# A change to a kernel

A Trainium2 kernel in Tile. Each change is traced through the code before it is run; then its result is given, and at the end why.

## The inputs

From the reference program:

~~~python
D_MODEL = 1024
BATCH = 1
SEQ = 2048
DEPTH = 1
DEC_BATCH = 8
DEC_SEQ = 8
PAST_LEN = 16384
PAGE_SIZE = 128
D_MIX = 2 * D_MODEL
W_POOL = D_MIX // 2
W_LRU = D_MIX - W_POOL
POOL_WINDOWS = (2, 4, 8, 16)
N_POOL_GROUPS = 4
POOL_GROUP = W_POOL // N_POOL_GROUPS
POOL_BUF = 15
LRU_HEADS = 8
LRU_HEAD_DIM = W_LRU // LRU_HEADS
CONV_WIDTH = 4
CONV_BUF = CONV_WIDTH - 1
LRU_C = 8.0
NORM_EPS = 1e-6
D_IN = 2 * W_POOL + 2 * W_LRU
kernel_name = "hymba_pool_rglru_decoder_step"
_drawn_inputs = setup_inputs
def setup_inputs(seed: int = 0) -> dict:
    key = jax.random.key(seed)
    ks = jax.random.split(key, 20)
    f32 = jnp.float32
    a0 = jax.random.uniform(ks[15], (DEPTH, W_LRU), f32, 0.9, 0.999)
    a_base = a0 ** (1.0 / LRU_C)
    return {
        "x_prompt": jax.random.normal(ks[0], (BATCH, SEQ, D_MODEL), f32),
        "x_sample": jax.random.normal(ks[1], (DEC_BATCH, DEC_SEQ, D_MODEL), f32),
        "state_pool": jax.random.normal(ks[2], (DEPTH, DEC_BATCH, POOL_BUF, W_POOL), f32),
        "state_conv": jax.random.normal(ks[3], (DEPTH, DEC_BATCH, CONV_BUF, W_LRU), f32),
        "state_lru": 0.5 * jax.random.normal(ks[4], (DEPTH, DEC_BATCH, W_LRU), f32),
        "norm_pre": 1.0 + 0.1 * jax.random.normal(ks[5], (DEPTH, D_MODEL), f32),
        "norm_post": 1.0 + 0.1 * jax.random.normal(ks[6], (DEPTH, D_MODEL), f32),
        "w_in": jax.random.normal(ks[7], (DEPTH, D_MODEL, D_IN), f32) * D_MODEL ** -0.5,
        "pool_w": jax.random.normal(ks[8], (DEPTH, N_POOL_GROUPS, POOL_GROUP, POOL_GROUP), f32) * POOL_GROUP ** -0.5,
        "pool_scale": 1.0 + 0.1 * jax.random.normal(ks[9], (DEPTH, W_POOL), f32),
        "conv_w": jax.random.normal(ks[10], (DEPTH, CONV_WIDTH, W_LRU), f32) * CONV_WIDTH ** -0.5,
        "conv_b": 0.02 * jax.random.normal(ks[11], (DEPTH, W_LRU), f32),
        "lru_wa": jax.random.normal(ks[12], (DEPTH, LRU_HEADS, LRU_HEAD_DIM, LRU_HEAD_DIM), f32) * LRU_HEAD_DIM ** -0.5,
        "lru_ba": 0.02 * jax.random.normal(ks[13], (DEPTH, W_LRU), f32),
        "lru_wx": jax.random.normal(ks[14], (DEPTH, LRU_HEADS, LRU_HEAD_DIM, LRU_HEAD_DIM), f32) * LRU_HEAD_DIM ** -0.5,
        "lru_bx": 0.02 * jax.random.normal(ks[16], (DEPTH, W_LRU), f32),
        "lru_lam": jnp.log(a_base) - jnp.log1p(-a_base),
        "w_out": jax.random.normal(ks[17], (DEPTH, D_MIX, D_MODEL), f32) * D_MIX ** -0.5,
    }
def setup_inputs(seed=0):
    import zlib
    import numpy as np
    out = dict(_drawn_inputs(seed))
    spreads = {}
    factors = {'lru_ba': 8.0, 'lru_bx': 7.673}
    for name, (base, spread) in spreads.items():
        noise = np.random.default_rng([zlib.crc32(name.encode()), seed]).standard_normal(out[name].shape)
        drawn = base * np.exp(spread * noise) if base else spread * noise
        out[name] = __import__('jax').numpy.asarray(drawn.astype(out[name].dtype))
    for name, factor in factors.items():
        out[name] = (out[name] * factor).astype(out[name].dtype)
    return out
~~~

## The kernel

This version passes the check below. Parts that the changes do not touch are left out, as marked.

~~~python
import math
from contextlib import ExitStack
import numpy as np
import concourse.bass as bass
import concourse.tile as tile
from concourse import mybir
from concourse._compat import with_exitstack
F32 = mybir.dt.float32
F32R = mybir.dt.float32r
I32 = mybir.dt.int32
AF = mybir.ActivationFunctionType
ALU = mybir.AluOpType
P = 128
D = 1024
KT = D // P
T_P = 2048
N_S, S_S = 8, 8
T_ALL = T_P + N_S * S_S
CW = 426
CHUNKS = [(s, min(s + CW, T_ALL)) for s in range(0, T_ALL, CW)]
NCH = len(CHUNKS)
LAST = NCH - 1
XO = 16
XR = [(s - (XO if e == T_ALL else 0), e) for s, e in CHUNKS]
assert all(b - a <= CW for a, b in XR)
PW = T_P - CHUNKS[LAST][0]
PB = 15
CB = 3
SP_ST = PB + S_S
SC_ST = CB + S_S
W_LRU_LAST = PW + N_S * SC_ST
TW = max(PB + CW, W_LRU_LAST, 512)
EW = max(PB + CW, PB + PW + N_S * SP_ST, 512)
NG = 4
WINDOWS = (2, 4, 8, 16)
NH = 8
NBLK = 16
EPS = 1e-6
LOG2E = 1.4426950408889634
LN2_HI = 0.693359375
LN2_LO = -2.12194440e-4
ROUND = 12582912.0
PIECE = 512
C_SCALE, C_CW, C_CB, C_BA, C_BX, C_LAM, C_NP = 0, 8, 40, 48, 56, 64, 72
N_PAR = 80
WIN_LATE = (3,)
T3, T1, T2, T4 = range(4)
PER_SLOT = KT * CW // (2 * PIECE)
N_PAIR = T_P // (2 * P)
LATE = 544
R01_AT = 3
R_AT = 7
N_TT = (T_ALL + P - 1) // P
@with_exitstack
def hymba_kernel(
    ctx: ExitStack,
    tc: tile.TileContext,
    xt: bass.AP,
    x: bass.AP,
    w_in: bass.AP,
    w_pt: bass.AP,
    pool_w: bass.AP,
    lru_w: bass.AP,
    w_out: bass.AP,
    par: bass.AP,
    norm_post: bass.AP,
    st_pool: bass.AP,
    st_conv: bass.AP,
    st_lru: bass.AP,
    y: bass.AP,
    o_pool: bass.AP,
    o_conv: bass.AP,
    o_lru: bass.AP,
):
    nc = tc.nc
    sb = ctx.enter_context(tc.tile_pool(name="sb", bufs=1))
    ps = ctx.enter_context(tc.tile_pool(name="ps", bufs=4, space=bass.MemoryType.PSUM))
    def t_tile(name, dtype=F32):
        return sb.tile([P, TW], dtype, tag="t", bufs=T_BUFS, name=name)
    def e_tile(name):
        return sb.tile([P, EW], F32, tag="e", bufs=E_BUFS, name=name)
    def raw_tile(name):
        return sb.tile([P, 512], F32, tag="raw", bufs=RAW_BUFS, name=name)
    def half_tile(name, dtype=F32R):
        return sb.tile([P, 2, 4 * P], dtype, tag="whl", bufs=8, name=name)
    def z_psum(name):
        return ps.tile([P, 512], F32, tag="z", bufs=4, name=name)
    def s_psum(name):
        return ps.tile([P, 512], F32, tag="s", bufs=4, name=name)
    def split(hi, lo, src, hi_eng, lo_eng):
        if hi_eng is nc.scalar:
            hi_eng.copy(out=hi, in_=src)
        else:
            hi_eng.tensor_copy(out=hi, in_=src)
        lo_eng.tensor_tensor(out=lo, in0=src, in1=hi.bitcast(F32), op=ALU.subtract)
    nc.scalar.preload_act_table_set("natural_log_exp_and_others")
    parT = sb.tile([P, N_PAR], F32, name="parT")
    def col(base, i):
        return parT[:, base + i:base + i + 1]
    ones = sb.tile([P, P], F32, name="ones")
    nc.vector.memset(ones, 1.0)
    epsT = sb.tile([P, 2], F32, name="epsT")
    nc.vector.memset(epsT[:, 0:1], EPS)
    nc.vector.memset(epsT[:, 1:2], -1.0)
    epsT, neg1 = epsT[:, 0:1], epsT[:, 1:2]
    ident = sb.tile([P, P], F32, name="ident")
    nc.gpsimd.memset(ident, 1.0)
    nc.gpsimd.affine_select(out=ident, in_=ident, pattern=[[-1, P]], compare_op=ALU.is_equal, fill=0.0,
                            base=0, channel_multiplier=1)
    rcnt = sb.tile([P, PB], F32, name="rcnt")
    for i in range(PB):
        nc.gpsimd.memset(rcnt[:, i:i + 1], 1.0 / (i + 1))
    lam4 = sb.tile([P, NH], F32, name="lam4")
    def softplus4():
        lam = parT[:, C_LAM:C_LAM + NH]
        V = nc.vector
        s8 = sb.tile([P, 6, NH], F32, name="s8")
        n8 = sb.tile([P, NH], I32, name="n8")
        z, n, r, q, e, m = (s8[:, i, :] for i in range(6))
        V.tensor_scalar(out=m, in0=lam, scalar1=-1.0, scalar2=0.0, op0=ALU.mult, op1=ALU.max)
        V.scalar_tensor_tensor(out=z, in0=lam, scalar=-1.0, in1=lam, op0=ALU.mult, op1=ALU.max)
        V.tensor_scalar(out=n, in0=z, scalar1=LOG2E, scalar2=126.0, op0=ALU.mult, op1=ALU.min)
        V.tensor_scalar(out=n, in0=n, scalar1=ROUND, scalar2=-ROUND, op0=ALU.add, op1=ALU.add)
        V.scalar_tensor_tensor(out=r, in0=n, scalar=LN2_HI, in1=z, op0=ALU.mult, op1=ALU.subtract)
        V.scalar_tensor_tensor(out=r, in0=n, scalar=LN2_LO, in1=r, op0=ALU.mult, op1=ALU.add)
        V.tensor_scalar(out=r, in0=r, scalar1=-1.0, scalar2=None, op0=ALU.max)
        V.tensor_scalar(out=q, in0=r, scalar1=1.0 / math.factorial(8), scalar2=None, op0=ALU.mult)
        for i in range(7, 0, -1):
            V.scalar_tensor_tensor(out=q, in0=q, scalar=1.0 / math.factorial(i), in1=r, op0=ALU.add, op1=ALU.mult)
        V.tensor_scalar(out=n, in0=n, scalar1=-1.0, scalar2=127.0, op0=ALU.mult, op1=ALU.add)
        V.tensor_copy(out=n8, in_=n)
        V.tensor_scalar(out=n8, in0=n8, scalar1=23, scalar2=None, op0=ALU.logical_shift_left)
        V.scalar_tensor_tensor(out=e, in0=q, scalar=1.0, in1=n8.bitcast(F32), op0=ALU.add, op1=ALU.mult)
        V.tensor_scalar(out=q, in0=e, scalar1=2.0, scalar2=None, op0=ALU.add)
        V.reciprocal(out=q, in_=q)
        V.tensor_tensor(out=e, in0=e, in1=q, op=ALU.mult)
        V.tensor_tensor(out=r, in0=e, in1=e, op=ALU.mult)
        V.tensor_scalar(out=q, in0=r, scalar1=1.0 / 15, scalar2=None, op0=ALU.mult)
        for i in range(6, 0, -1):
            V.scalar_tensor_tensor(out=q, in0=q, scalar=1.0 / (2 * i + 1), in1=r, op0=ALU.add, op1=ALU.mult)
        V.scalar_tensor_tensor(out=q, in0=q, scalar=1.0, in1=e, op0=ALU.add, op1=ALU.mult)
        V.scalar_tensor_tensor(out=q, in0=q, scalar=2.0, in1=m, op0=ALU.mult, op1=ALU.add)
        V.tensor_scalar(out=lam4, in0=q, scalar1=4.0, scalar2=None, op0=ALU.mult)
    mixed = tc.dram_tile([P, NBLK, T_ALL], F32, name="mixed")
    def load_w(blk):
        t = []
        for h in range(2):
            r = raw_tile(f"wr{blk}_{h}")
            nc.sync.dma_start(out=r, in_=w_in[blk, :, 512 * h:512 * (h + 1)])
            t.append(half_tile(f"w{blk}_{h}"))
            split(t[h][:, 0, :], t[h][:, 1, :], r, nc.scalar, nc.gpsimd)
        return t
    def load_small(src, n, name):
        r = raw_tile(name + "r")
        nc.sync.dma_start(out=r[:, :n], in_=src)
        return split_small(r, n, name)
    def split_small(r, n, name):
        t = sb.tile([P, 2, 512], F32R, tag="sw", bufs=1, name=name)
        split(t[:, 0, :n], t[:, 1, :n], r[:, :n], nc.scalar, nc.gpsimd)
        return t
    wtd = tc.dram_tile([P, 4, KT, PIECE], F32, name="wtd")
    s2d = tc.dram_tile([P, N_PAIR, 2, PIECE], F32, name="s2d")
    def tp_tile(name):
        return sb.tile([P, 512], F32, tag="tp", bufs=4, name=name)
    def half_slot(name, dtype):
        return sb.tile([P, KT * CW], dtype, tag="xn", bufs=2 * NCH, name=name)
    xn = [None] * NCH
    xraw = [None] * NCH
    def load_x(c, k0, k1):
        lo, hi = XR[c]
        W = hi - lo
        if xraw[c] is None:
            xraw[c] = half_slot(f"xr{c}", F32)
        dst = xraw[c][:, k0 * W:k1 * W].rearrange("p (k t) -> p k t", t=W)
        return nc.sync.dma_start(out=dst, in_=xt[:, k0:k1, lo:hi])
    def x_part(c, k):
        lo, hi = XR[c]
        W = hi - lo
        if xraw[c] is not None:
            return xraw[c][:, k * W:(k + 1) * W]
        t = raw_tile(f"x{c}_{k}")[:, :W]
        nc.sync.dma_start(out=t, in_=xt[:, k, lo:hi])
        return t
    tok = sb.tile([P, 3, N_TT], F32, name="tok")
    nc.vector.memset(tok, 1.0)
    tok_box = {}
    def load_tok(i, slot):
        lo, hi = i * P, min((i + 1) * P, T_ALL)
        t = tok_box[i] = slot[:hi - lo, i % 3 * D:(i % 3 + 1) * D]
        nc.sync.dma_start(out=t, in_=x[lo:hi, :])
    def tok_square(i):
        t = tok_box[i]
        nc.scalar.activation(out=t, in_=t, func=AF.Square, accum_out=tok[:t.shape[0], 0, i:i + 1])
    def tok_rsqrt(i0, i1):
        V = nc.vector
        ms, u, r = (tok[:, i, i0:i1] for i in range(3))
        V.tensor_scalar(out=ms, in0=ms, scalar1=1.0 / D, scalar2=EPS, op0=ALU.mult, op1=ALU.add)
        nc.scalar.activation(out=r, in_=ms, func=AF.Ln)
        nc.scalar.activation(out=r, in_=r, func=AF.Exp, scale=-0.5)
        V.tensor_tensor(out=u, in0=ms, in1=r, op=ALU.mult)
        V.scalar_tensor_tensor(out=u, in0=u, scalar=-0.5, in1=r, op0=ALU.mult, op1=ALU.mult)
        V.scalar_tensor_tensor(out=r, in0=u, scalar=1.5, in1=r, op0=ALU.add, op1=ALU.mult)
    diags = {}
    def r_parts(c):
        lo, hi = XR[c]
        for i in range(lo // P, (hi - 1) // P + 1):
            n = min(P, T_ALL - i * P)
            yield i, n, max(lo, i * P), min(hi, i * P + n)
    def r_diag(c):
        lo = XR[c][0]
        dg = diags[c] = tp_tile(f"dg{c}")
        for i, n, a, b in r_parts(c):
            nc.scalar.activation(out=dg[:n, a - lo:b - lo], in_=ident[:n, a - i * P:b - i * P], func=AF.Copy,
                                 scale=tok[:n, 2, i:i + 1])
    def r_rows(c):
        lo, hi = XR[c]
        R = s_psum(f"r{c}")[:, :hi - lo]
        for i, n, a, b in r_parts(c):
            nc.tensor.matmul(R[:, a - lo:b - lo], lhsT=ones[:n, :], rhs=diags[c][:n, a - lo:b - lo],
                             start=True, stop=True)
        return R
    def normalise(c, r, lo_engs, squares={}):
        W = XR[c][1] - XR[c][0]
        if xn[c] is None:
            xn[c] = half_slot(f"xh{c}", F32R), half_slot(f"xl{c}", F32R)
        los = []
        def lo():
            if los:
                p, src = los.pop(0)
                lo_part(c, p, src, lo_engs[p.start // W * len(lo_engs) // KT])
        for k in range(KT):
            src = x_part(c, k)
            last = nc.vector.scalar_tensor_tensor(
                out=src, in0=src, scalar=col(C_NP, k), in1=r, op0=ALU.mult, op1=ALU.mult)
            n = 1 if xraw[c] is None or (c == 1 and k < 2) else 2
            if n == 1 or k % 2:
                k0 = k + 1 - n
                if n == 2:
                    src = xraw[c][:, k0 * W:(k + 1) * W]
                p = slice(k0 * W, (k + 1) * W)
                nc.scalar.copy(out=xn[c][0][:, p], in_=src)
                for j in squares.get(k, ()):
                    tok_square(j)
                lo()
                los.append((p, src))
        lo()
        return last
    def lo_part(c, p, src, eng):
        eng.tensor_tensor(out=xn[c][1][:, p], in0=src, in1=xn[c][0][:, p].bitcast(F32), op=ALU.subtract)
    def w_k(w, k):
        if len(w) == 2:
            return (w[k // 4][:, i, (k % 4) * P:(k % 4 + 1) * P] for i in range(2))
        o = k % 2 * 256 + w[4] * P
        return (w[k // 2][:, i, o:o + P] for i in range(2))
    def z_k(out, w, c, k, ext=False):
        W = XR[c][1] - XR[c][0]
        o = 0 if ext or c < LAST else XO
        wh, wl = w_k(w, k)
        xh, xl = (xn[c][i][:, k * W + o:(k + 1) * W] for i in range(2))
        nc.tensor.matmul(out, lhsT=wh, rhs=xh, start=(k == 0), stop=False)
        nc.tensor.matmul(out, lhsT=wh, rhs=xl, start=False, stop=False)
        nc.tensor.matmul(out, lhsT=wl, rhs=xh, start=False, stop=(k == KT - 1))
    def z_matmul(w, c, name, ext=False):
        lo, hi = XR[c] if ext else CHUNKS[c]
        out = z_psum(name)[:, :hi - lo]
        for k in range(KT):
            z_k(out, w, c, k, ext)
        return out
    def mm3(out, terms):
        n = len(terms)
        for i, (wh, wl, ah, al) in enumerate(terms):
            nc.tensor.matmul(out, lhsT=wh, rhs=ah, start=(i == 0), stop=False)
            nc.tensor.matmul(out, lhsT=wh, rhs=al, start=False, stop=False)
            nc.tensor.matmul(out, lhsT=wl, rhs=ah, start=False, stop=(i == n - 1))
    def seq8(ap, base, stride, off, n):
        return ap[:, base:base + N_S * stride].rearrange("p (s t) -> p s t", t=stride)[:, :, off:off + n]
    def hist_tile(name):
        return sb.tile([P, 16], F32, tag="hist", bufs=4, name=name)
    def pool_evac(blk, j, c, Z, hist, rs):
        E = e_tile(f"e{blk}_{c}")
        W = CHUNKS[c][1] - CHUNKS[c][0]
        if c == 0:
            nc.gpsimd.memset(E[:, 0:PB], 0.0)
        elif hist is not None:
            nc.gpsimd.tensor_copy(out=E[:, 0:PB], in_=hist[:, :PB])
        if rs is not None:
            nc.vector.tensor_tensor(out=E[:, PB:PB + W], in0=Z, in1=rs, op=ALU.mult)
        elif c < LAST:
            nc.scalar.copy(out=E[:, PB:PB + W], in_=Z)
        else:
            if hist is None:
                nc.scalar.copy(out=E[:, 0:PB + PW], in_=Z[:, XO - PB:XO + PW])
                Z = Z[:, XO:]
            else:
                nc.scalar.copy(out=E[:, PB:PB + PW], in_=Z[:, :PW])
            nc.scalar.copy(
                out=seq8(E, PB + PW, SP_ST, PB, S_S),
                in_=Z[:, PW:].rearrange("p (s t) -> p s t", t=S_S),
            )
            sp = sb.tile([P, N_S, PB], F32, tag="sp", bufs=2, name=f"sp{blk}")
            nc.sync.dma_start(out=sp, in_=st_pool[blk])
            nc.gpsimd.tensor_copy(out=seq8(E, PB + PW, SP_ST, 0, PB), in_=sp)
        nh = None
        if c < (LAST if blk < 2 else LAST - 1):
            nh = hist_tile(f"hp{blk}_{c}")
            nc.gpsimd.tensor_copy(out=nh[:, :PB], in_=E[:, CW:CW + PB])
        return E, nh
    def pool_window(blk, g, c, E):
        w = WINDOWS[g]
        L = PB + CW if c < LAST else PB + PW + N_S * SP_ST
        src, sh = E, 1
        cur = None
        while sh < w:
            dst = (t_tile if g == 0 and c < LAST else e_tile)(f"s{blk}_{c}_{sh}")
            last = 2 * sh == w
            first = PB if last else 2 * sh - 1
            nc.vector.tensor_tensor(
                out=dst[:, first:L], in0=src[:, first:L], in1=src[:, first - sh:L - sh], op=ALU.add
            )
            src, sh = dst, 2 * sh
        S = src
        d = t_tile(f"d{blk}_{c}")
        W = CHUNKS[c][1] - CHUNKS[c][0]
        if c < LAST:
            nc.vector.scalar_tensor_tensor(
                out=d[:, :W], in0=S[:, PB:PB + W], scalar=1.0 / w, in1=E[:, PB:PB + W],
                op0=ALU.mult, op1=ALU.subtract)
        else:
            nc.vector.scalar_tensor_tensor(
                out=d[:, :PW], in0=S[:, PB:PB + PW], scalar=1.0 / w, in1=E[:, PB:PB + PW],
                op0=ALU.mult, op1=ALU.subtract)
            nc.vector.scalar_tensor_tensor(
                out=d[:, PW:W].rearrange("p (s t) -> p s t", t=S_S),
                in0=seq8(S, PB + PW, SP_ST, PB, S_S), scalar=1.0 / w,
                in1=seq8(E, PB + PW, SP_ST, PB, S_S), op0=ALU.mult, op1=ALU.subtract)
            op = sb.tile([P, N_S + 1, PB], F32, tag="op", bufs=1, name=f"op{blk}")
            nc.gpsimd.tensor_copy(out=op[:, 0, :], in_=E[:, PW:PW + PB])
            nc.gpsimd.tensor_copy(out=op[:, 1:, :], in_=seq8(E, PB + PW, SP_ST, S_S, PB))
            nc.sync.dma_start(out=o_pool[blk], in_=op)
        if c == 0:
            f = t_tile(f"df{blk}")
            nc.vector.tensor_tensor(out=f[:, :w - 1], in0=S[:, PB:PB + w - 1], in1=rcnt[:, :w - 1], op=ALU.mult)
            nc.vector.tensor_tensor(out=d[:, :w - 1], in0=f[:, :w - 1], in1=E[:, PB:PB + w - 1], op=ALU.subtract)
        if g and c < LAST:
            return d[:, :W]
        dh = t_tile(f"dh{blk}_{c}", F32R)
        dl = t_tile(f"dl{blk}_{c}", F32R)
        split(dh[:, :W], dl[:, :W], d[:, :W], nc.scalar, nc.gpsimd)
        return dh[:, :W], dl[:, :W]
    stores = []
    def pool_mm(g, c, ds, sgs, pw):
        Ys = []
        for j in range(2):
            Y = s_psum(f"y{2 * g + j}_{c}")[:, :CHUNKS[c][1] - CHUNKS[c][0]]
            mm3(Y, [
                (pw[:, 0, 256 * k + P * j:256 * k + P * (j + 1)], pw[:, 1, 256 * k + P * j:256 * k + P * (j + 1)],
                 ds[k][0], ds[k][1]) for k in range(2)])
            Ys.append(Y)
        return Ys
    def pool_out(g, c, sgs, Ys):
        lo, hi = CHUNKS[c]
        for j in range(2):
            blk = 2 * g + j
            nc.vector.scalar_tensor_tensor(
                out=sgs[j], in0=Ys[j], scalar=col(C_SCALE, blk), in1=sgs[j], op0=ALU.mult, op1=ALU.mult)
            stores.append(nc.sync.dma_start(out=mixed[:, blk, lo:hi], in_=sgs[j]))
    def load_pw(g):
        return load_small(pool_w[g], 512, f"pw{g}")
    def fold_load(g, q):
        r = raw_tile(f"wt{g}_{q}")
        nc.sync.dma_start(out=r, in_=w_pt[g, q])
        h = sb.tile([P, EW], F32R, tag="e", bufs=E_BUFS, name=f"wth{g}_{q}")[:, :512]
        l = sb.tile([P, 512], F32R, tag="raw", bufs=RAW_BUFS, name=f"wtl{g}_{q}")
        split(h, l, r, nc.scalar, nc.gpsimd)
        return h, l
    def fold_mm(g, q, hr, pw):
        F = s_psum(f"f{g}_{q}")
        for kk in range(2):
            o = [256 * i + P * kk for i in range(2)]
            mm3(F[:, 256 * kk:256 * (kk + 1)], [
                (hr[0][:, o[i]:o[i] + P], hr[1][:, o[i]:o[i] + P],
                 pw[:, 0, 256 * i:256 * (i + 1)], pw[:, 1, 256 * i:256 * (i + 1)]) for i in range(2)])
        t = wA[q]
        split(t[:, 0, :], t[:, 1, :], F, nc.scalar, nc.vector)
    def fold_q(g, q, pw):
        fold_mm(g, q, fold_load(g, q), pw)
# ... lines 387 to 393 left out
            def sub(j, o, a, b):
                nc.vector.tensor_tensor(out=o, in0=a, in1=b, op=ALU.subtract)
                nc.sync.dma_start(out=wtd[:, j, k, :], in_=o)
# ... lines 397 to 404 left out
    def load_in(t, blk):
        for h in range(2):
            r = raw_tile(f"wr{blk}_{h}")
            nc.sync.dma_start(out=r, in_=w_in[blk, :, 512 * h:512 * (h + 1)])
            split(t[h][:, 0, :], t[h][:, 1, :], r, nc.scalar, nc.gpsimd)
    def pool_direct(g, c, ds, sgs):
        lo, hi = CHUNKS[c]
        for j in range(2):
            blk = 2 * g + j
            nc.vector.scalar_tensor_tensor(
                out=sgs[j], in0=ds[j], scalar=col(C_SCALE, blk), in1=sgs[j], op0=ALU.mult, op1=ALU.mult)
            stores.append(nc.sync.dma_start(out=mixed[:, blk, lo:hi], in_=sgs[j]))
    def pool_tail(g, c, ds, sgs, pw):
        pool_out(g, c, sgs, pool_mm(g, c, ds, sgs, pw))
    def conv_stage(b, c, U, hist):
        W = CHUNKS[c][1] - CHUNKS[c][0]
        E = e_tile(f"u{b}_{c}")
        n = W if c < LAST else W_LRU_LAST
        if c < LAST:
            nc.scalar.copy(out=E[:, CB:CB + W], in_=U)
        else:
            nc.scalar.copy(out=E[:, CB:CB + PW], in_=U[:, :PW])
            nc.scalar.copy(
                out=seq8(E, CB + PW, SC_ST, CB, S_S),
                in_=U[:, PW:].rearrange("p (s t) -> p s t", t=S_S),
# ... lines 430 to 437 left out
        nc.scalar.activation(
            out=xs, in_=U if c < LAST else E[:, CB:CB + n], func=AF.Identity,
            scale=col(C_CW + 8 * CB, b), bias=col(C_CB, b))
        for k in range(CB):
            nc.vector.scalar_tensor_tensor(
                out=xs, in0=E[:, k:k + n], scalar=col(C_CW + 8 * k, b), in1=xs, op0=ALU.mult, op1=ALU.add)
        nh = None
        if c < LAST:
            nh = hist_tile(f"hu{b}_{c}")
            nc.gpsimd.tensor_copy(out=nh[:, :CB], in_=E[:, CW:CW + CB])
        else:
            nc.gpsimd.tensor_copy(out=oc[:, b, 0:CB], in_=E[:, PW:PW + CB])
# ... lines 450 to 452 left out
    def conv_split(b, c, xs):
        n = xs.shape[-1]
        xh = t_tile(f"xh{b}_{c}", F32R)[:, :n]
        xl = t_tile(f"xl{b}_{c}", F32R)[:, :n]
        split(xh, xl, xs, nc.scalar, nc.gpsimd)
        return xh, xl
    def gate_matmuls(b, c, xh, xl):
        lw = lws[:, :, 256 * (b % 2):256 * (b % 2) + 256]
        n = xh.shape[-1]
        R = s_psum(f"r{b}_{c}")[:, :n]
        I = s_psum(f"i{b}_{c}")[:, :n]
        mm3(R, [(lw[:, 0, 0:P], lw[:, 1, 0:P], xh, xl)])
        mm3(I, [(lw[:, 0, P:2 * P], lw[:, 1, P:2 * P], xh, xl)])
        return R, I
    def lru_gates(b, c, xs, R, I):
        n = xs.shape[-1]
        rv = half_tile(f"rv{b}_{c}", F32)
        r, v = rv[:, 0, :n], rv[:, 1, :n]
        gi = t_tile(f"tg{b}_{c}")[:, :n]
        nc.scalar.activation(out=r, in_=R, func=AF.Sigmoid, bias=col(C_BA, b))
        nc.scalar.activation(out=gi, in_=I, func=AF.Sigmoid, bias=col(C_BX, b))
        nc.scalar.activation(out=r, in_=r, func=AF.Tanh, scale=lam4[:, b:b + 1])
        nc.scalar.activation(out=v, in_=r, func=AF.Identity, bias=ones[:, 0:1])
        nc.gpsimd.tensor_tensor(out=gi, in0=gi, in1=xs, op=ALU.mult)
        return r, gi, v
    def lru_scan(b, c, r, gi, v, prev_h):
        nc.vector.scalar_tensor_tensor(out=r, in0=r, scalar=2.0, in1=v, op0=ALU.mult, op1=ALU.mult)
        if c == 0:
            nc.vector.memset(r[:, 0:1], 1.0)
        nc.vector.scalar_tensor_tensor(out=gi, in0=r, scalar=1e-6, in1=gi, op0=ALU.max, op1=ALU.mult)
        nc.scalar.activation(out=v, in_=v, func=AF.Identity, scale=2.0, bias=neg1)
        if c == LAST:
            nc.vector.memset(seq8(v, PW, SC_ST, CB - 1, 1), 0.0)
            nc.vector.tensor_copy(out=seq8(gi, PW, SC_ST, CB - 1, 1), in_=stl[:, b].rearrange("p (s t) -> p s t", t=1))
        h = r
        nc.vector.tensor_tensor_scan(
            out=h, data0=v, data1=gi, initial=0.0 if c == 0 else prev_h, op0=ALU.mult, op1=ALU.add)
        nh = None
        if c < LAST:
            nh = hist_tile(f"hh{b}_{c}")[:, 0:1]
            nc.gpsimd.tensor_copy(out=nh, in_=h[:, CW - 1:CW])
        return h, nh
    def lru_out(b, c, h, sg):
        lo, hi = CHUNKS[c]
        W = hi - lo
        if c < LAST:
            nc.gpsimd.tensor_tensor(out=sg, in0=sg, in1=h, op=ALU.mult)
        else:
            nc.gpsimd.tensor_copy(out=ol[:, b, 0:1], in_=h[:, PW - 1:PW])
            nc.gpsimd.tensor_copy(
                out=ol[:, b, 1:].rearrange("p (s t) -> p s t", t=1), in_=seq8(h, PW, SC_ST, SC_ST - 1, 1))
            nc.gpsimd.tensor_tensor(out=sg[:, :PW], in0=sg[:, :PW], in1=h[:, :PW], op=ALU.mult)
            s3 = sg[:, PW:W].rearrange("p (s t) -> p s t", t=S_S)
            nc.gpsimd.tensor_tensor(out=s3, in0=s3, in1=seq8(h, PW, SC_ST, CB, S_S), op=ALU.mult)
    def lru_store(s):
        b, c = STEPS[s]
        lo, hi = CHUNKS[c]
        nc.sync.dma_start(out=mixed[:, 8 + b, lo:hi], in_=S[s]["sg"])
    V, G, A = nc.vector, nc.gpsimd, nc.scalar
    WST = {0: 0, 1: 1, 8: 2}
    wst = half_slot("wst", F32)
    w9r = [raw_tile(f"w9r{h}") for h in range(2)]
    wt = {b: [half_tile(f"w{b}_{h}") for h in range(2)] for b in (0, 1, 8, 9)}
    wA, wB = wt[0] + wt[1], wt[8] + wt[9]
    def stage_w(b, h0, h1):
        o = 1024 * WST[b]
        nc.sync.dma_start(out=wst[:, o + 512 * h0:o + 512 * h1], in_=w_in[b, :, 512 * h0:512 * h1])
    def w_src(b, h):
        return wst[:, 1024 * WST[b] + 512 * h:1024 * WST[b] + 512 * (h + 1)] if b in WST else w9r[h]
    def w_hi(b, h, eng):
        (eng.copy if eng is A else eng.tensor_copy)(out=wt[b][h][:, 0, :], in_=w_src(b, h))
    def w_lo(b, h, eng):
        eng.tensor_tensor(out=wt[b][h][:, 1, :], in0=w_src(b, h), in1=wt[b][h][:, 0, :].bitcast(F32), op=ALU.subtract)
    xg = [None] * KT
    def x_g(k):
        xg[k] = t_tile(f"x0g{k}")[:, :CW]
        V.tensor_scalar(out=xg[k], in0=x_part(0, k), scalar1=col(C_NP, k), scalar2=None, op0=ALU.mult)
    def x_hi(k):
        A.copy(out=xn[0][0][:, k * CW:(k + 1) * CW], in_=xg[k])
    def x_lo(k, eng):
        p = slice(k * CW, (k + 1) * CW)
        eng.tensor_tensor(out=xn[0][1][:, p], in0=xg[k], in1=xn[0][0][:, p].bitcast(F32), op=ALU.subtract)
    xn[0] = half_slot("xh0", F32R), half_slot("xl0", F32R)
    slots = [half_slot(f"tok{i}", F32) for i in range(3)]
    r0 = sb.tile([P, LATE], F32, tag="late", bufs=1, name="r0")[:, :CW]
    Z0 = [z_psum(n)[:, :CW] for n in ("v0_0", "v1_0", "g0_0", "g1_0")]
    prevE0, ds0 = [None, None], []
    with tc.manual_schedule():
        nc.sync.dma_start(out=parT, in_=par)
        load_x(0, 0, 1)
        stage_w(0, 0, 1)
        load_x(0, 1, 2)
        load_x(0, 2, 4)
        stage_w(1, 0, 1)
        stage_w(0, 1, 2)
        load_x(0, 4, 6)
        stage_w(1, 1, 2)
        load_x(0, 6, 8)
        stage_w(8, 0, 2)
        for i in range(3):
            load_tok(i, slots[0])
        for h in range(2):
            nc.sync.dma_start(out=w9r[h], in_=w_in[9, :, 512 * h:512 * (h + 1)])
        load_tok(3, slots[1])
        load_x(1, 0, 4)
        for i in range(4, 7):
            load_tok(i, slots[i // 3])
        load_x(1, 4, 8)
        pw0r = raw_tile("pw0r")
        nc.sync.dma_start(out=pw0r, in_=pool_w[0])
        load_x(2, 0, 8)
        x_g(0)
        x_hi(0)
        w_hi(0, 0, A)
        x_lo(0, V)
        w_lo(0, 0, V)
        x_g(1)
        x_hi(1)
        x_lo(1, G)
        w_hi(1, 0, V)
        w_lo(1, 0, G)
        x_g(2)
        x_hi(2)
        x_g(3)
        x_hi(3)
        x_lo(2, V)
        w_hi(0, 1, A)
        x_lo(3, G)
        w_lo(0, 1, V)
        x_g(4)
        x_hi(4)
        x_g(5)
        x_hi(5)
        x_lo(4, V)
        x_g(6)
        x_hi(6)
        x_lo(5, G)
        w_hi(1, 1, V)
        w_lo(1, 1, G)
        x_g(7)
        x_hi(7)
        x_lo(6, V)
        x_lo(7, V)
        for h in range(2):
            w_hi(8, h, A)
            w_lo(8, h, G)
        for i in range(3):
            tok_square(i)
        for h in range(2):
            w_hi(9, h, A)
            w_lo(9, h, G)
        for i in range(3, 7):
            tok_square(i)
        for i in range(7, 9):
            load_tok(i, slots[2])
        load_x(3, 0, KT)
        lag = 4
        for k in range(KT + lag):
            if k < KT:
                z_k(Z0[0], wt[0], 0, k)
            if k >= lag:
                z_k(Z0[1], wt[1], 0, k - lag)
        for i in range(9, 12):
            load_tok(i, slots[1])
        tok_rsqrt(0, 7)
        for k in range(KT):
            z_k(Z0[2], wt[8], 0, k)
        r_diag(1)
        r_diag(0)
        for k in range(KT):
            if k == R01_AT:
                r1, R0 = r_rows(1), r_rows(0)
                A.copy(out=r0, in_=R0)
            z_k(Z0[3], wt[9], 0, k)
        normalise(1, r1, [V], {3: (7,), 5: (8,), 7: (9,)})
        Es, sgs0 = [], []
        for j in range(2):
            E, prevE0[j] = pool_evac(j, j, 0, Z0[j], None, r0)
            Es.append(E)
        tok_rsqrt(7, 10)
        r_diag(2)
        for i in range(10, 12):
            tok_square(i)
        for i in range(12, 15):
            load_tok(i, slots[2])
        pw0 = split_small(pw0r, 512, "pw0")
        for j in range(2):
            sg = t_tile(f"sg{j}_0")[:, :CW]
            V.tensor_tensor(out=sg, in0=Z0[2 + j], in1=r0, op=ALU.mult)
            sgs0.append(sg)
        for j in range(2):
            ds0.append(pool_window(j, 0, 0, Es[j]))
        pend = (0, 0, ds0, sgs0, pw0)
        todo_silu = [(sg, sg) for sg in sgs0]
        prev = prevE0
        LO_ENGS = {2: [V], 3: [V, G, V, G], 4: [V, G]}
        for c in range(1, NCH):
            n = c + 1 if c < LAST else None
            W = CHUNKS[c][1] - CHUNKS[c][0]
            Z = [(s_psum if c == 1 else z_psum)(f"v{j}_{c}")[:, :W] for j in range(2)]
            E, ds, sgs = [None, None], [], []
            def evac(j):
                E[j], prev[j] = pool_evac(j, j, c, Z[j], prev[j], None)
            def gate(j):
                Zg = z_psum(f"g{j}_{c}")[:, :W]
                for k in range(KT):
                    z_k(Zg, wt[8 + j], c, k)
                sgs.append(t_tile(f"sg{j}_{c}")[:, :W])
                return sgs[j], Zg
            def silus():
                for sg, Zg in todo_silu:
                    A.activation(out=sg, in_=Zg, func=AF.Silu)
            if c == 1:
                for k in range(KT):
                    for j in range(2):
                        z_k(Z[j], wt[j], c, k)
                r = r_rows(n)
                for j in range(2):
                    evac(j)
                Zg = [gate(0)]
            else:
                for k in range(KT):
                    z_k(Z[0], wt[0], c, k)
                    if k == R_AT and n:
                        r = r_rows(n)
                evac(0)
                silus()
                if n and c not in WIN_LATE:
                    ds.append(pool_window(0, 0, c, E[0]))
                for k in range(KT):
                    z_k(Z[1], wt[1], c, k)
                evac(1)
            Ys = pool_mm(*pend)
            if c > 1:
                Zg = [gate(0)]
            if n:
                last = normalise(n, r, LO_ENGS[n], {1: (12,), 3: (13,), 5: (14,)} if c == 1 else {})
            if c == 1:
                for i in range(15, 17):
                    load_tok(i, slots[2])
                    tok_square(i)
                tok_rsqrt(10, 17)
                r_diag(3)
                silus()
            while len(ds) < 2:
                ds.append(pool_window(len(ds), 0, c, E[len(ds)]))
            pool_out(0, c - 1, pend[3], Ys)
            if c == LAST:
                Ys = pool_mm(0, c, ds, sgs, pw0)
                pw = load_pw(1)
                hr = [fold_load(1, 0)]
            Zg.append(gate(1))
            todo_silu = Zg
            if c == 2:
                r_diag(4)
                normalise(0, r0, [G])
            if c == LAST:
                silus()
                fold_mm(1, 0, hr[0], pw)
                pool_out(0, c, sgs, Ys)
            pend = (0, c, ds, sgs, pw0)
    for q in range(1, 4):
        fold_q(1, q, pw)
    for j in range(2):
        load_in(wB[2 * j:2 * j + 2], 10 + j)
    combos = w_combos()
    for g in range(1, NG):
        prevE = [None, None]
        for c in range(NCH):
            with tc.issue_after(stores[-1].ins):
                for _ in range(3):
                    next(combos, None)
            W = CHUNKS[c][1] - CHUNKS[c][0]
            ds, sgs = [], []
            def values():
                for j in range(2):
                    blk = 2 * g + j
                    Z = z_matmul(wA[2 * j:2 * j + 2] if c == LAST else wA + [j], c, f"v{blk}_{c}", c == LAST)
                    if c == LAST and g + 1 == NG:
                        wv.append(load_w(16 + 8 * j))
                    E, prevE[j] = pool_evac(blk, j, c, Z, prevE[j], None)
                    ds.append(pool_window(blk, g, c, E))
            def gate_blocks():
                for j in range(2):
                    blk = 2 * g + j
                    Z = z_matmul(wB[2 * j:2 * j + 2], c, f"g{blk}_{c}")
                    if c == LAST and g + 1 < NG:
                        load_in(wB[2 * j:2 * j + 2], blk + 10)
                    sg = t_tile(f"sg{blk}_{c}")[:, :W]
                    nc.scalar.activation(out=sg, in_=Z, func=AF.Silu)
                    sgs.append(sg)
            if c == 0 and g > 1:
                pool_tail(*pend)
                pw = load_pw(g)
                gate_blocks()
                for q in range(4):
                    fold_q(g, q, pw)
                values()
            else:
                wv = []
                values()
                if c == LAST - 1:
                    for j in range(2):
                        load_in(wA[2 * j:2 * j + 2], 2 * g + j)
                gate_blocks()
            if c < LAST:
                pool_direct(g, c, ds, sgs)
            pend = (g, c, ds, sgs, pw)
    wu, wgl = wv
    late = sb.tile([P, LATE], F32, tag="late", bufs=1, name="late")
# ... lines 763 to 766 left out
    with tc.issue_after(stores[-1].ins):
        nc.sync.dma_start(out=stc, in_=st_conv)
        nc.sync.dma_start(out=stl, in_=st_lru)
    with tc.issue_after(last.ins):
        softplus4()
    TILES = [(s, min(s + P, T_ALL)) for s in range(0, T_ALL, P)]
    SHORT = len(TILES) - 1
    def w_job(blk, h, box):
        def load():
            r = raw_tile(f"wr{blk}_{h}")
            nc.sync.dma_start(out=r, in_=w_in[blk, :, 512 * h:512 * (h + 1)])
            return r
        def work(r, lo_eng):
            t = half_tile(f"w{blk}_{h}")
            box.setdefault(blk, []).append(t)
            split(t[:, 0, :], t[:, 1, :], r, nc.scalar, lo_eng)
        return load, work
    def gate_w_job(b):
        def load():
            r = raw_tile(f"lw{b}")[:, :256]
            nc.sync.dma_start(out=r, in_=lru_w[b])
            return r
        def work(r, lo_eng):
            o = 256 * (b % 2)
            split(lws[:, 0, o:o + 256], lws[:, 1, o:o + 256], r, nc.scalar, lo_eng)
        return load, work
# ... lines 793 to 805 left out
    def run_jobs(js, engs):
        rs = [j[0]() for j in js]
        for i, (j, r) in enumerate(zip(js, rs)):
            j[1](r, engs[i % len(engs)])
    wslots, acc_t = {}, []
    def region(r, k, i):
        p = r * KT + k
        if p // PER_SLOT not in wslots:
            wslots[p // PER_SLOT] = half_slot(f"ws{p // PER_SLOT}", F32R)
        o = (p % PER_SLOT * 2 + i) * PIECE
        return wslots[p // PER_SLOT][:, o:o + PIECE]
    W_SRC = {"b11": (0, 0), "b21": (1, 0), "b22": (1, 1)}
# ... lines 818 to 828 left out
    def w_split(r, k, src, lo_eng=None):
        split(region(r, k, 0), region(r, k, 1), src, nc.scalar, lo_eng or nc.vector)
    def load_region(r, j, k0, k1, lo_eng=None):
        for k in range(k0, k1):
            w_split(r, k, w_load(j, k), lo_eng)
    def acc(i):
        while len(acc_t) <= i:
# ... lines 836 to 841 left out
            else:
                acc_t.append(t_tile(f"ac{j}")[:, :PIECE])
        return acc_t[i]
    ACC_SLOT = KT * CW // PIECE
    acc_slot = [None]
    def stage(name, e):
        return (raw_tile, tp_tile)[e](name)
    def load_a(i, q, e):
        lo, hi = TILES[i]
        r = stage(f"a{i}_{q}_{e}", e)
        b0 = 8 * q + 4 * e
        nc.sync.dma_start(out=r.rearrange("p (b t) -> p b t", t=P), in_=mixed[:, b0:b0 + 4, lo:hi])
        return r
    def fg_tile(name, dtype=F32R):
        return sb.tile([P, 2, 512], dtype, tag="fg", bufs=1, name=name)
    def split_a(name, src, lo_eng=None, tile_fn=None):
        t = (tile_fn or half_tile)(name)
        split(t[:, 0, :], t[:, 1, :], src, nc.scalar, lo_eng or nc.vector)
        return t
    def tt(out, a, b, op=ALU.subtract, eng=None):
        (eng or nc.vector).tensor_tensor(out=out, in0=a, in1=b, op=op)
    def product(bank, a, r, start, stop, c0=0, c1=PIECE):
        for k in range(KT):
            ah, al = (a[k // 4][:, i, (k % 4) * P:(k % 4 + 1) * P] for i in range(2))
            wh, wl = (region(r, k, i)[:, c0:c1] for i in range(2))
            out = bank[:, c0:c1]
            nc.tensor.matmul(out, lhsT=ah, rhs=wh, start=start and k == 0, stop=False)
            nc.tensor.matmul(out, lhsT=ah, rhs=wl, start=False, stop=False)
            nc.tensor.matmul(out, lhsT=al, rhs=wh, start=False, stop=stop and k == KT - 1)
    def product_short(bank, a, r):
        for k in range(KT):
            ah = a[k // 4][:, (k % 4) * P:(k % 4 + 1) * P]
            for i in range(2):
                nc.tensor.matmul(bank, lhsT=ah, rhs=region(r, k, i), start=(k == 0 and i == 0),
                                 stop=(k == KT - 1 and i == 1))
    A = {}
# ... lines 878 to 880 left out
    def new_bank(name):
        n_bank[0] += 1
        return (z_psum, s_psum)[n_bank[0] % 2](name)
    def load_11(g):
        raws["a", g] = [load_a(2 * g, 0, e) for e in range(2)]
    def prep_11(g, tile_fn=None):
        A["p1", g] = [split_a(f"a11_{g}_{e}", raws["a", g][e], None, tile_fn if e == 0 else None) for e in range(2)]
    def load_s3(g):
        raws["b", g] = [[load_a(2 * g + i, 0, e) for i in range(2)] for e in range(2)]
    def prep_s3(g):
        A["p7", g] = []
        for e in range(2):
            r11, r21 = raws["b", g][e]
            tt(r21, r11, r21)
            A["p7", g].append(split_a(f"s3_{g}_{e}", r21))
    def p1_mm(g):
        bank["a", g] = new_bank(f"p1_{g}")
        product(bank["a", g], A["p1", g], 0, True, True)
    def p1_out(g):
        nc.scalar.copy(out=acc(g), in_=bank["a", g])
    def p1(g):
        p1_mm(g)
        p1_out(g)
    def p7(g):
        b = new_bank(f"p7_{g}")
        product(b, A["p7", g], 1, True, True)
        tt(acc(N_PAIR + g), b, acc(g), ALU.add)
    def short_a(q):
        lo, hi = TILES[SHORT]
        n = hi - lo
        ts = []
        for e in range(2):
            t = t_tile(f"as{q}_{e}", F32R)[:, :PIECE]
            ts.append(t)
            r = stage(f"as{q}_{e}", e).rearrange("p (b t) -> p b t", t=P)[:, :, :n]
# ... lines 916 to 921 left out
    def load_2(g):
        for q, i, key in ((0, 2 * g, "x"), (0, 2 * g + 1, "y"), (1, 2 * g + 1, "z")):
            rr[key, g] = [load_a(i, q, e) for e in range(2)]
    def prep_s2(g):
        A["p6", g] = []
        for e in range(2):
            x1, y1, z1 = (rr[key, g][e] for key in "xyz")
            tt(y1, y1, z1, ALU.add)
            tt(x1, y1, x1)
            A["p6", g].append(split_a(f"s2_{g}_{e}", x1))
            nc.sync.dma_start(out=s2d[:, g, e, :], in_=x1)
    def prep_22(g):
        A["p4", g] = [split_a(f"a22_{g}_{e}", rr["z", g][e]) for e in range(2)]
    def prep_s1(g):
        A["p5", g] = [split_a(f"s1_{g}_{e}", rr["y", g][e]) for e in range(2)]
    def p6(g):
        b = new_bank(f"p6_{g}")
        product(b, A["p6", g], 2, True, True)
        tt(acc(2 * N_PAIR + g % 2), b, acc(g), ALU.add)
        tt(acc(N_PAIR + g), b, acc(N_PAIR + g), ALU.add)
    def p4(g):
        b = bank["c", g] = new_bank(f"p4_{g}")
        product(b, A["p4", g], 1, True, True)
        tt(acc(2 * N_PAIR + 2 + g % 2), b, acc(N_PAIR + g), ALU.add)
    def stats(i, n=P):
        return sb.tile([P, 8], F32, tag="st", bufs=3, name=f"st{i}")[:n]
    def load_res(i):
        lo, hi = TILES[i]
        xs = []
        for h in range(2):
            xr = e_tile(f"xr{i}_{h}")[:hi - lo, :PIECE]
            nc.sync.dma_start(out=xr, in_=x[lo:hi, h * PIECE:(h + 1) * PIECE])
            xs.append(xr)
        return xs
    def square(o, junk, st, g):
        nc.scalar.activation(out=junk, in_=o, func=AF.Square, accum_out=st[:, g:g + 1])
    def rsqrt_cols(st, n_sq):
        V = nc.vector
        ms, r, u = st[:, 5:6], st[:, 6:7], st[:, 7:8]
        V.tensor_scalar(out=ms, in0=st[:, 0:1], scalar1=1.0 / D, scalar2=EPS, op0=ALU.mult, op1=ALU.add)
        for g in range(1, n_sq):
            V.scalar_tensor_tensor(out=ms, in0=st[:, g:g + 1], scalar=1.0 / D, in1=ms, op0=ALU.mult, op1=ALU.add)
        nc.scalar.activation(out=r, in_=ms, func=AF.Sqrt)
        V.tensor_scalar(out=u, in0=ms, scalar1=-0.5, scalar2=None, op0=ALU.mult)
        V.reciprocal(out=r, in_=r)
        V.tensor_scalar(out=u, in0=u, scalar1=r, scalar2=r, op0=ALU.mult, op1=ALU.mult)
        V.tensor_scalar(out=r, in0=u, scalar1=1.5, scalar2=r, op0=ALU.add, op1=ALU.mult)
        return r
    def finish(i, os, r, xs):
        lo, hi = TILES[i]
# ... lines 972 to 978 left out
    def p5(g):
        b = new_bank(f"p5_{g}")
        product(b, A["p5", g], 0, True, True)
        i = 2 * g + 1
        xs = load_res(i)
# ... lines 984 to 991 left out
    def load_4(g):
        rr["w", g] = [load_a(2 * g, 1, e) for e in range(2)]
        rr["s", g] = []
        for e in range(2):
            r = stage(f"s2r{g}_{e}", e)
            nc.sync.dma_start(out=r, in_=s2d[:, g, e, :])
            rr["s", g].append(r)
    def prep_12(g):
        A["p2", g] = [split_a(f"a12_{g}_{e}", rr["w", g][e]) for e in range(2)]
    def prep_s4(g):
        A["p3", g] = []
        for e in range(2):
            s2 = rr["s", g][e]
            tt(s2, rr["w", g][e], s2)
            A["p3", g].append(split_a(f"s4_{g}_{e}", s2))
    R21, R22 = 2, 1
    def p2(g):
        b = bank["d", g] = new_bank(f"p2_{g}")
        product(b, A["p2", g], R21, True, True)
        tt(acc(g), b, acc(g), ALU.add)
    def p3(g):
        b = bank["e", g] = new_bank(f"p3_{g}")
        product(b, A["p3", g], R22, True, True)
        i = 2 * g
        xs = load_res(i)
# ... lines 1017 to 1022 left out
    def p3_last(g):
        V = nc.vector
        i = 2 * g
        lo, hi = TILES[i]
        H = PIECE // 2
# ... lines 1028 to 1033 left out
        def gain(h, a, o):
            tt(ys[h][:, a], o, gp[:, h * PIECE + a.start:h * PIECE + a.stop], ALU.mult)
        gain(0, slice(0, PIECE), c11)
        halves = [slice(h * H, (h + 1) * H) for h in range(2)]
        for h, a in enumerate(halves):
            product(bs[h], A["p3", g], R22, True, True, a.start, a.stop)
        for h, a in enumerate(halves):
            tt(c12[:, a], bs[h][:, a], c12[:, a], ALU.add)
# ... lines 1042 to 1050 left out
    S_ = {}
    def short_1():
        S_["fg"] = fg_tile("fg", F32)
        b = new_bank("s1")
        product_short(b, S_["a1"], 0)
        nc.scalar.copy(out=S_["fg"][:, 0, :], in_=b)
    def short_2():
        b = new_bank("s2")
        product_short(b, S_["a1"], 0)
        f, g = (S_["fg"][:, i, :] for i in range(2))
        tt(g, b, f, ALU.add)
    def short_3(h):
        b = new_bank(f"s3{h}")
        product_short(b, S_["a2"], (R21, R22)[h])
        f = S_["fg"][:, h, :]
        tt(f, b, f, ALU.add)
    def short_out():
        lo, hi = TILES[SHORT]
# ... lines 1069 to 1081 left out
    held = []
# ... lines 1083 to 1094 left out
    STEPS = [(b, c) for b in range(NH) for c in range(NCH)]
    S = {}
    def tail_scan(s):
        b, c = STEPS[s]
        t = S[s]
        t["h"], t["nh"] = lru_scan(b, c, *t["rgv"], S[s - 1]["nh"] if c else None)
    def tail_out(s):
        b, c = STEPS[s]
        lru_out(b, c, S[s]["h"], S[s]["sg"])
    def gate_sg(s):
        b, c = STEPS[s]
        W = CHUNKS[c][1] - CHUNKS[c][0]
        sg = t_tile(f"lsg{b}_{c}")[:, :W]
        nc.scalar.activation(out=sg, in_=S[s]["G"], func=AF.Sigmoid)
        S[s]["sg"] = sg
    def gate_sg_mul(s):
        nc.vector.tensor_tensor(out=S[s]["sg"], in0=S[s]["sg"], in1=S[s]["G"], op=ALU.mult)
    def recip(s):
        v = S[s]["rgv"][2]
        nc.vector.reciprocal(out=v, in_=v)
    def gates(s):
        b, c = STEPS[s]
        t = S[s]
        R, I = gate_matmuls(b, c, *t["x"])
        t["rgv"] = lru_gates(b, c, t["xs"], R, I)
    lws = None
    V, G = nc.vector, nc.gpsimd
    def sqrt(s):
        r = S[s]["rgv"][0]
        nc.scalar.activation(out=r, in_=r, func=AF.Sqrt)
    with tc.manual_schedule():
        for s, (b, c) in enumerate(STEPS):
# ... lines 1127 to 1132 left out
            U = z_matmul(w_box[16 + b], c, f"u{b}_{c}")
            if s == 0:
                pool_tail(*pend)
                lws = sb.tile([P, 2, 512], F32R, tag="sw", bufs=1, name="lws")
# ... lines 1137 to 1203 left out
    gp = sb.tile([P, D], F32, tag="sw", bufs=1, name="gp")
# ... lines 1205 to 1265 left out
T_BUFS = 9
RAW_BUFS = 4
E_BUFS = 4
_OUTS = [
# ... lines 1270 to 1282 left out
    def cols(v):
        return v.reshape(-1, P).T
# ... lines 1285 to 1293 left out
def kernel(**inputs):
# ... lines 1295 to 1299 left out
    for name, a in _lay_out(inputs).items():
        a = np.ascontiguousarray(a)
        arrays[f"in_{name}"] = a
        args.append(nc.dram_tensor(f"in_{name}", a.shape, mybir.dt.from_np(a.dtype), kind="ExternalInput").ap())
    for i, (shape, dtype) in enumerate(_OUTS):
        args.append(nc.dram_tensor(f"out_{i}", shape, mybir.dt.from_np(np.dtype(dtype)), kind="ExternalOutput").ap())
    with tile.TileContext(nc, schedule_with_timeline_sim=True) as tc:
        hymba_kernel(tc, *args)
    r = _run(nc, [arrays], core_ids=[0]).results[0]
# ... lines 1309 to 1318 left out
~~~

## The check

Each version is built for the chip and then run in the instruction-level simulator with its race detector on. The run must end, and the outputs must be finite and agree with the reference within bounds. A version can fail by a data race, a semaphore race, a deadlock, NaN or inf, wrong values, a read of memory that it has not written, or a refusal by the build. The simulator fills memory that was never written with NaN and refuses most reads of bytes that still belong to an earlier tile. Tile gives a tile its slot at its first write; tiles of one tag take their slots in the order in which the code first writes them, while other ready work may be reordered; a deadlock over slots is found when the kernel is built.

## Change 1, to the kernel above

~~~diff
--- before.py
+++ after.py
@@ -48,7 +48,9 @@
 PER_SLOT = KT * CW // (2 * PIECE)
 N_PAIR = T_P // (2 * P)
 LATE = 544
-R01_AT = 3
+R1_AT = 1
+R0_AT = 1
+N_WARM = 9
 R_AT = 7
 N_TT = (T_ALL + P - 1) // P
 @with_exitstack
@@ -184,9 +186,9 @@
     tok = sb.tile([P, 3, N_TT], F32, name="tok")
     nc.vector.memset(tok, 1.0)
     tok_box = {}
-    def load_tok(i, slot):
+    def load_tok(i, slot, pos):
         lo, hi = i * P, min((i + 1) * P, T_ALL)
-        t = tok_box[i] = slot[:hi - lo, i % 3 * D:(i % 3 + 1) * D]
+        t = tok_box[i] = slot[:hi - lo, pos * D:(pos + 1) * D]
         nc.sync.dma_start(out=t, in_=x[lo:hi, :])
     def tok_square(i):
         t = tok_box[i]
@@ -534,6 +536,7 @@
         eng.tensor_tensor(out=xn[0][1][:, p], in0=xg[k], in1=xn[0][0][:, p].bitcast(F32), op=ALU.subtract)
     xn[0] = half_slot("xh0", F32R), half_slot("xl0", F32R)
     slots = [half_slot(f"tok{i}", F32) for i in range(3)]
+    sq1 = slots[2]
     r0 = sb.tile([P, LATE], F32, tag="late", bufs=1, name="r0")[:, :CW]
     Z0 = [z_psum(n)[:, :CW] for n in ("v0_0", "v1_0", "g0_0", "g1_0")]
     prevE0, ds0 = [None, None], []
@@ -549,18 +552,20 @@
         stage_w(1, 1, 2)
         load_x(0, 6, 8)
         stage_w(8, 0, 2)
-        for i in range(3):
-            load_tok(i, slots[0])
+        load_x(1, 0, 4)
+        load_x(1, 4, 8)
         for h in range(2):
             nc.sync.dma_start(out=w9r[h], in_=w_in[9, :, 512 * h:512 * (h + 1)])
-        load_tok(3, slots[1])
-        load_x(1, 0, 4)
-        for i in range(4, 7):
-            load_tok(i, slots[i // 3])
-        load_x(1, 4, 8)
+        for i in range(4):
+            load_tok(i, slots[i // 3], i % 3)
         pw0r = raw_tile("pw0r")
         nc.sync.dma_start(out=pw0r, in_=pool_w[0])
         load_x(2, 0, 8)
+        for i in range(6, 8):
+            load_tok(i, slots[1], i - 5)
+        warm = s_psum("warm")[:, :P]
+        for _ in range(N_WARM):
+            nc.tensor.matmul(warm, lhsT=ones, rhs=ones, start=True, stop=True)
         x_g(0)
         x_hi(0)
         w_hi(0, 0, A)
@@ -596,15 +601,20 @@
         for h in range(2):
             w_hi(8, h, A)
             w_lo(8, h, G)
-        for i in range(3):
-            tok_square(i)
+        for h in range(2):
+            p = slice(h * 4 * CW, (h + 1) * 4 * CW)
+            A.activation(out=sq1[:, p], in_=xraw[1][:, p], func=AF.Square)
         for h in range(2):
             w_hi(9, h, A)
             w_lo(9, h, G)
-        for i in range(3, 7):
+        acc1 = t_tile("xa1")[:, :CW]
+        for n in (4, 2, 1):
+            V.tensor_tensor(out=sq1[:, :n * CW] if n > 1 else acc1, in0=sq1[:, :n * CW],
+                            in1=sq1[:, n * CW:2 * n * CW], op=ALU.add)
+        for i in range(4):
             tok_square(i)
-        for i in range(7, 9):
-            load_tok(i, slots[2])
+        for i in range(8, 11):
+            load_tok(i, slots[2], i - 8)
         load_x(3, 0, KT)
         lag = 4
         for k in range(KT + lag):
@@ -612,29 +622,37 @@
                 z_k(Z0[0], wt[0], 0, k)
             if k >= lag:
                 z_k(Z0[1], wt[1], 0, k - lag)
-        for i in range(9, 12):
-            load_tok(i, slots[1])
-        tok_rsqrt(0, 7)
+        r1 = t_tile("xr1")[:, :CW]
         for k in range(KT):
             z_k(Z0[2], wt[8], 0, k)
-        r_diag(1)
+            if k == R1_AT:
+                ms1 = s_psum("ms1")[:, :CW]
+                nc.tensor.matmul(ms1, lhsT=ones, rhs=acc1, start=True, stop=True)
+        A.activation(out=r1, in_=ms1, func=AF.Ln, scale=1.0 / D, bias=epsT)
+        A.activation(out=r1, in_=r1, func=AF.Exp, scale=-0.5)
+        V.scalar_tensor_tensor(out=acc1, in0=ms1, scalar=D * EPS, in1=r1, op0=ALU.add, op1=ALU.mult)
+        V.scalar_tensor_tensor(out=acc1, in0=acc1, scalar=-0.5 / D, in1=r1, op0=ALU.mult, op1=ALU.mult)
+        V.scalar_tensor_tensor(out=r1, in0=acc1, scalar=1.5, in1=r1, op0=ALU.add, op1=ALU.mult)
+        tok_rsqrt(0, 4)
         r_diag(0)
         for k in range(KT):
-            if k == R01_AT:
-                r1, R0 = r_rows(1), r_rows(0)
-                A.copy(out=r0, in_=R0)
+            if k == R0_AT:
+                R0 = r_rows(0)
             z_k(Z0[3], wt[9], 0, k)
-        normalise(1, r1, [V], {3: (7,), 5: (8,), 7: (9,)})
+        A.copy(out=r0, in_=R0)
+        normalise(1, r1, [V], {3: (6,), 5: (7,), 7: (8,)})
         Es, sgs0 = [], []
         for j in range(2):
             E, prevE0[j] = pool_evac(j, j, 0, Z0[j], None, r0)
             Es.append(E)
-        tok_rsqrt(7, 10)
+        tok_square(9)
+        tok_rsqrt(6, 10)
         r_diag(2)
-        for i in range(10, 12):
-            tok_square(i)
-        for i in range(12, 15):
-            load_tok(i, slots[2])
+        tok_square(10)
+        for i in range(11, 14):
+            load_tok(i, slots[1], i - 11)
+        for i in range(14, 17):
+            load_tok(i, slots[2], i - 14)
         pw0 = split_small(pw0r, 512, "pw0")
         for j in range(2):
             sg = t_tile(f"sg{j}_0")[:, :CW]
@@ -686,10 +704,9 @@
             if c > 1:
                 Zg = [gate(0)]
             if n:
-                last = normalise(n, r, LO_ENGS[n], {1: (12,), 3: (13,), 5: (14,)} if c == 1 else {})
+                last = normalise(n, r, LO_ENGS[n], {1: (11,), 3: (12,), 5: (13,)} if c == 1 else {})
             if c == 1:
-                for i in range(15, 17):
-                    load_tok(i, slots[2])
+                for i in range(14, 17):
                     tok_square(i)
                 tok_rsqrt(10, 17)
                 r_diag(3)
~~~

### Trace

1. The diff, hunk by hunk.
   - Constants: `R01_AT` becomes `R1_AT`, `R0_AT` and `N_WARM`.
   - `load_tok` takes `pos`, the column third inside a `tok` slot (tag `xn`).
   - `sq1 = slots[2]` is an alias of the third token slot.
   - Load order: chunk 1 comes earlier. Token tiles 0-2 go to `slots[0]`; 3, 6, 7 go to `slots[1]`. A `warm` PSUM tile (tag `s`) gets nine matmuls.
   - Squares of chunk 1 go into `sq1`, then a tree add into `acc1` (tag `t`). Tiles 8-10 are loaded into `slots[2]`.
   - `r1` (tag `t`) now comes from `ms1` (tag `s`). `r_diag(1)` and `r_rows(1)` go. `tok_rsqrt(0, 4)` and `(6, 10)` replace the earlier ranges.
   - Tiles 11-13 go into `slots[1]`, 14-16 into `slots[2]`. The squares of 11, 12, 13 sit inside `normalise(2, ...)`, and those of 14-16 follow it.

2. Which token tiles are needed? `XR` is 0-426, 426-852, 852-1278, 1278-1704, 1688-2112. `r_parts` gives tiles 0-3 for chunk 0, 6-9 for chunk 2, 9-13 for chunk 3 and 13-16 for chunk 4. Tiles 4 and 5 served chunk 1 alone, and `r_diag(1)` is gone. `tok_rsqrt(0, 4)`, `(6, 10)` and `(10, 17)` cover every remaining column. Tiles 6, 7, 8 are squared in `normalise(1)`, and 9 by `tok_square(9)` before `tok_rsqrt(6, 10)`. No column is missing.

3. Does the new r for chunk 1 have the right value? `sq1` holds 8 × 426 squares. The adds with n = 4, 2, 1 fold 8 blocks to 4, to 2, then into `acc1`. `ones` as the stationary operand sums over 128 partitions, so `ms1` is the sum over D = 1024. Ln with `scale=1.0 / D, bias=epsT`, then Exp with -0.5, gives the estimate. The refinement forms (sum + D·EPS)·r, times -0.5/D·r, plus 1.5, times r: one Newton step of the inverse square root. `xraw[1]` is still raw then, since `normalise(1)` scales it later. The value closes.

4. Operands: `ms1` has 426 fp32 columns, within one 2 KiB bank. Each VectorE instruction has just one PSUM input (`in0=ms1`), and GpSimd touches no PSUM. `warm` is 128 columns, written from `ones`, memset earlier, and nothing reads it. These are legal under the PSUM page of the Trainium skill.

5. Tag `s`, four slots: the order is `warm`, `ms1`, `r0`, `v0_1`, `v1_1`, `r2`, then the two Y tiles. `v1_1` reuses `warm`, `r2` reuses `ms1` after the Newton read, the first Y reuses `r0` after `A.copy(out=r0, in_=R0)`, and the second reuses `v0_1` after its evacuation. Each release precedes its need in code order.

6. Tag `t`, nine slots: eight `x0g` tiles, then `xa1` as the ninth. `xr1` reuses an `x0g` slot whose `x_lo` came earlier. Both new tiles end by `normalise(1)`. This also closes.

7. Overwriting: tiles 8-10 land in `slots[2]` after the tree adds read `sq1`. Tiles 11-13 land in `slots[1]` after `tok_square(7)` at k=5 of `normalise(1)`, and 14-16 in `slots[2]` after `tok_square(10)`. These are writes to the same tile, so Tile's access history orders them.

8. Tag `xn` has `bufs=2 * NCH` = 10 slots. First writes in order: `xr0`, `wst`, `xr1`, `tok0`, `tok1`, `xr2`, `xh0`, `xl0`, `tok2` (the Square into `sq1`), `xr3`. That fills all ten. In `normalise(1)` `xh1` and `xl1` need two: `wst` is finished after `w_lo(8, 1, G)`, and `tok0` after `tok_square(2)`. Both precede, so these are served.

9. `normalise(2, ...)` at c = 1 needs `xh2` and `xl2`. Which tiles are finished by then? `xr1` ended with `normalise(1)`, so `xh2` takes it at k=1. The others:
   - `xr0` is read again by `normalise(0, r0, [G])` at c == 2.
   - `xh0` and `xl0` are rewritten there.
   - `xr2` is being read, and `xr3` waits for `normalise(3)`.
   - `xh1` and `xl1` feed the remaining chunk 1 matmuls.
   - `tok1` holds tiles 11, 12, 13.
   - `tok2` holds 14, 15, 16, squared after `normalise(2)`.

   With `xh2` that is ten live tiles. `xl2` is the eleventh.

10. Can `tok1` be released before `xl2` is written? The squares are `{1: (11,), 3: (12,), 5: (13,)}`. With n = 2, at k=1 `scalar.copy` writes `xh2`, tile 11 is squared, `lo()` finds `los` empty and the pair is appended. At k=3 the copy runs, tile 12 is squared, and `lo()` issues `lo_part` on VectorE: the first write of `xl2`. `tok_square(13)` comes only at k=5. So the slot wanted at k=3 is freed by an instruction two trips later.

11. Could the later square still run first? The code is inside `tc.manual_schedule()`, whose hand-interleaved order is taken as each engine's order. VectorE holds `lo_part` at k=3, then the `scalar_tensor_tensor` of k=4 and k=5. ScalarE's copy at k=5 reads those VectorE results and stands before `tok_square(13)`. The PSUM page says the ScalarE and VectorE queues are strict FIFO. Hence `lo_part` waits for `tok1`, `tok1` for `tok_square(13)`, that for the k=5 copy, and the copy for VectorE behind `lo_part`: a cycle. Only a scheduler free to hoist `tok_square(13)` would escape.

12. Was the earlier arrangement free of it? Before, `slots[1]` ended with `tok_square(11)`, ahead of `normalise(2)`, while 12-14 used `slots[2]`. Nine tiles were live at k=3, and `xl2` took `tok1`. Moving 11-13 into `slots[1]` removes that spare slot.

13. The remaining sites, `pool_evac` and `r_diag(3)`, follow the square of tile 16 and the range `(10, 17)`, so their values would be right. The left-out lines of other helpers do not enter this region's count.

14. The arithmetic, operands and column coverage hold. The one fault is the slot cycle over tag `xn` at `xl2`, present whenever the manual order is kept, and met at build time before any data is computed. The forecast is a deadlock over slots, the residual doubt being how strictly the manual region fixes order.

Verdict before the run: it deadlocks (chance of passing: 14 in 100).

### Result

The version deadlocked.

~~~text
DeadlockException: Deadlock detected!
Tile xl2_526 (needed by I-535, InstTensorTensor from kernel.py::251) is waiting for a slot of tag 'xn' of pool 'sb' (bufs=10); all of that tag's slots are held by tok1_109, tok2_110, xh0_106, xh1_339, xh2_525, xl0_107, xl1_340, xr0_119, xr2_141, xr3_216.
If the tiles on a line above must be live at the same time, raise bufs= for their tag or give some of them another tag.
  line 1323, in kernel: with tile.TileContext(nc, schedule_with_timeline_sim=True) as tc:
~~~

## Trying a fix

Steps 9 to 11 found it: the message's `xl2_526`, wanted by I-535, is their eleventh `xn` tile, and its ten holders match step 9. The repair must put `tok_square(13)`, the last use of `tok1_109`, ahead of `lo_part` in the manual order.

~~~diff
--- before.py
+++ after.py
@@ -705,5 +705,5 @@
                 Zg = [gate(0)]
             if n:
-                last = normalise(n, r, LO_ENGS[n], {1: (11,), 3: (12,), 5: (13,)} if c == 1 else {})
+                last = normalise(n, r, LO_ENGS[n], {1: (11, 12, 13)} if c == 1 else {})
             if c == 1:
                 for i in range(14, 17):
~~~

At k=1 `los` is still empty, so all three squares precede the first write of `xl2` at k=3 and need only loads already issued. `tok1` is then free and ten slots suffice. At c == 2, `xh3` and `xl3` can take `xr2` and `tok2`, both finished by then. No tile or load is added. The remaining risk is a later slot wait or race that this deadlock hid, which the printed order does not suggest. Chance of passing: 87 in 100.

The patched version passed the check.

The run confirms that squaring tile 13 before the subtraction at k=3 ends the slot wait and that nothing it hid fails this check; the patched version was not run on a chip. The patch cures the fault for the check and keeps the whole change except the spread of squares 12 and 13 over later trips. By code order key 3 would also do for tile 13, since the squares stand before `lo()`; no run tested that. The sentence that the repair must move the square is too strict: the message also names a larger `bufs` or another tag for some of the tiles, and neither was tried.

## Why change 1 failed

A tile's first write waits for the last use of a tile whose slot it takes, so that use must not stand behind the write on in-order engine queues. The first half comes from the way slots are given out, the second from the order that `tc.manual_schedule()` keeps on ScalarE and VectorE, whose queues the PSUM page of the Trainium skill calls strict FIFO. Before the change, `slots[1]` was done with ahead of the call, which left one slot spare.

On a chip. The build stops while the instructions are being ordered, so no program exists and nothing reaches a chip.

The trace in hindsight. Steps 9 to 11 decided it, and step 12's count of nine before the change is right.

Step 4 is false in "Each VectorE instruction has just one PSUM input": of the six new VectorE instructions, only the first Newton one reads `ms1`; three tree adds and two Newton steps read SBUF alone. Its legality conclusion stands.

Step 13 is false in placing `pool_evac` after the square of tile 16: its calls for chunks 0 and 1 of group 0 stand before that square in the code, and only the other calls follow it. Those two chunks take `r0` or no scale there, so their values do not hang on that order, and what the step says of `r_diag(3)` is right.

Step 11 reads `tc.manual_schedule()` as keeping code order without its definition printed. The deadlock, and the pass of the patched version, in which only the place of the squares moved, bear that reading out. Its sentence "Only a scheduler free to hoist `tok_square(13)` would escape" is too narrow: with ScalarE's order kept, running the `scalar_tensor_tensor` of k=4 and k=5 ahead of `lo_part` on VectorE would also break the cycle, since neither needs what `lo_part` writes.

To carry over. When a change prolongs the use of a tile in a full tag, as by moving loads into another slot, recount the live tiles at each new tile's first write. Where no slot is free there, check that the last use which frees one does not wait, even through another engine, for that write or for work behind it on an in-order engine queue.
